# A change to a kernel

A Trainium2 kernel in Tile. Each change is traced through the code before it is run; then its result is given, and at the end why.

## The inputs

From the reference program:

~~~python
D_MODEL = 1024
BATCH = 1
SEQ = 2048
DEPTH = 2
GRID_W = 64
CTX_LEN = 256
D_CHUNK = D_MODEL // 4
D_ATTN = D_MODEL // 2
D_LRU = D_MODEL // 4
D_MIX = D_CHUNK + D_ATTN + D_LRU
CHUNK = 128
A_GROUPS = 4
A_GDIM = D_CHUNK // A_GROUPS
HEAD_DIM = 64
N_HEADS = D_ATTN // HEAD_DIM
N_KV_HEADS = N_HEADS // 4
GQA_GROUP = N_HEADS // N_KV_HEADS
D_KV = N_KV_HEADS * HEAD_DIM
Q_BLOCK = 128
ROPE_THETA = 10000.0
LRU_BLOCKS = 4
LRU_BDIM = D_LRU // LRU_BLOCKS
CONV_W = 4
LRU_C = 8.0
N_DIR = 2
IN_SPLITS = (D_CHUNK, D_CHUNK, D_CHUNK,
             D_ATTN, D_KV, D_KV, D_ATTN,
             D_LRU, D_LRU)
IN_OFFSETS = tuple(int(s) for s in np.cumsum(IN_SPLITS)[:-1])
D_IN = int(sum(IN_SPLITS))
ALPHA = (2.0 * DEPTH) ** 0.25
BETA = (8.0 * DEPTH) ** -0.25
LN_EPS = 1e-6
RMS_EPS = 1e-6
kernel_name = "hybrid_parallel_groups_dit_block"
_first_inputs = setup_inputs
_narrow_inputs = setup_inputs
~~~

The reference program's inputs, by name, type and shape:

~~~text
x: float32 [1, 2048, 1024]
c: float32 [1, 1024]
ctx: float32 [1, 256, 1024]
c_ctx: float32 [1024]
w_ada: float32 [2, 1024, 3072]
b_ada: float32 [2, 3072]
w_in: float32 [2, 1024, 2560]
a_norm_g: float32 [2, 256]
a_norm_b: float32 [2, 256]
a_ws: float32 [2, 4, 128, 128]
a_bs: float32 [2, 4, 128]
q_norm_g: float32 [2, 64]
k_norm_g: float32 [2, 64]
conv_w: float32 [2, 4, 256]
conv_b: float32 [2, 256]
lru_wr: float32 [2, 2, 4, 64, 64]
lru_br: float32 [2, 2, 256]
lru_wi: float32 [2, 2, 4, 64, 64]
lru_bi: float32 [2, 2, 256]
lru_lam: float32 [2, 2, 256]
w_o: float32 [2, 1024, 1024]
ln_g: float32 [2, 1024]
ln_b: float32 [2, 1024]
~~~

## The kernel

This version passes the check below. Parts that the changes do not touch are left out, as marked.

~~~python
import math
from contextlib import ExitStack
from types import SimpleNamespace
import concourse.bass as bass
import concourse.tile as tile
from concourse import mybir
from concourse._compat import with_exitstack
F32 = mybir.dt.float32
F16 = mybir.dt.float16
BF16 = mybir.dt.bfloat16
I32 = mybir.dt.int32
AF = mybir.ActivationFunctionType
OP = mybir.AluOpType
AX = mybir.AxisListType.X
PSUM = bass.MemoryType.PSUM
DRAM = bass.MemoryType.DRAM
D = 1024
KC = 8
SEQ = 2048
CTX = 256
TB = 256
NB = 1 + SEQ // TB
NKT = (CTX + SEQ) // 128
D_IN = 2560
ALPHA = (2.0 * 2) ** 0.25
LN_EPS = 1e-6
RMS_EPS = 1e-6
WS = 256.0
CS = 2.0 ** 6
HS = 0.5 / WS
GC = 0.044715
GT = math.sqrt(2.0 / math.pi)
def rows_bcast(src, n, parts=128):
    return bass.AP(tensor=src.tensor, offset=src.offset, ap=[[0, parts], [1, n]])
class Router:
    def __init__(self, open_pool, groups):
        self.by = {}
        for i, tags in enumerate(groups):
            pool = open_pool(i)
            for t in tags.split():
                self.by[t] = pool
    def tile(self, shape, dtype, name, tag=None, bufs=None):
        kw = {} if bufs is None else {"bufs": bufs}
        return self.by[tag or name].tile(shape, dtype, name=name, tag=tag or name, **kw)
# ... lines 45 to 50 left out
):
    nc = tc.nc
    DEPTH = w_in.shape[0]
    V, S, G, T = nc.vector, nc.scalar, nc.gpsimd, nc.tensor
    cst = ctx.enter_context(tc.tile_pool(name="cst", bufs=1))
    dr = ctx.enter_context(tc.tile_pool(name="dr", bufs=1, space=DRAM))
    idF = cst.tile([128, 128], F32, name="idF")
    idH = cst.tile([128, 128], F16, name="idH")
    nhalf = cst.tile([128, 32], F32, name="nhalf")
    vs = cst.tile([128, KC, 4], F16, name="vs")
    sel = cst.tile([4, 2], F32, name="sel")
    adaT = [[cst.tile([128, KC, 2], F32, name=f"adaT{l}{j}") for j in range(2)] for l in range(DEPTH)]
    gate_d = [dr.tile([2, D], F32, name=f"gate_d{l}") for l in range(DEPTH)]
    x1_d = dr.tile([SEQ, D], F32, name="x1_d")
    c1_d = dr.tile([CTX, D], F32, name="c1_d")
    KK = cst.tile([128, 2, NKT, 128], F16, name="KK")
    KB = cst.tile([65, 2, NKT, 128], F16, name="KB")
    VX = cst.tile([128, NKT, 2, 130], F16, name="VX")
    MZ = [cst.tile([128, 2, 65], F16, name=f"MZ{i}") for i in range(3)]
    def rsq(pool, dst, src, scale, eps, n):
        t = pool.tile([128, n], F32, name="rsq_t", tag=f"rsq{n}", bufs=2)
        G.tensor_scalar(t, src, scale, eps, op0=OP.mult, op1=OP.add)
        G.tensor_tensor(dst, t, nhalf[:, :n], op=OP.pow)
    def consts_late():
        V.memset(nhalf, -0.5)
        V.tensor_copy(idH, idF)
        V.memset(VX[:, :, :, 128:129], 1.0)
        for m in MZ:
            V.memset(m, 0.0)
        G.memset(KB[64:65], 1.0)
    def ada_start():
        with tc.tile_pool(name="c0", bufs=1) as p, tc.tile_pool(name="c0p", bufs=1, space=PSUM) as pp:
            craw = p.tile([16, 128], F32, name="craw")
# ... lines 84 to 86 left out
            for j in range(2):
                bt = p.tile([4, D], F32, name=f"bt{j}")
# ... lines 89 to 91 left out
            iot = p.tile([128, 128], I32, name="iot")
# ... lines 93 to 96 left out
            def load():
                j, k = len(ws) // KC, len(ws) % KC
                ws.append(p.tile([128, D], F32, name="wada", tag="wada", bufs=6))
                nc.sync.dma_start(ws[-1], w_ada[0, k * 128:(k + 1) * 128, j * D:(j + 1) * D])
            for _ in range(6):
                load()
            accs = [pp.tile([4, 2, 512], F32, name=f"acc{j}") for j in range(2)]
            rows = [bt.rearrange("p (a b) -> p a b", b=512) for bt in bts]
            def row(j, n):
                V.scalar_tensor_tensor(rows[j][:, n], accs[j][:, n], 1.0 / (CS * WS), rows[j][:, n],
                                       op0=OP.mult, op1=OP.add)
            def turn(j):
                tp = pp.tile([128, KC, 2], F32, name=f"tp{j}")
                for k in range(KC):
                    T.matmul(tp[:, k], rows[j][:, k // 4, k % 4 * 128:(k % 4 + 1) * 128], sel, start=True, stop=True)
                tps.append(tp)
            def split(i):
                w = ws[i].rearrange("p (a b) -> p a b", b=512)
                wh = p.tile([128, 2, 512], F16, name="wadh", tag="wadh", bufs=3)
                wl = p.tile([128, 2, 512], F16, name="wadl", tag="wadl", bufs=3)
                S.activation(wh, w, AF.Copy, scale=WS)
                V.scalar_tensor_tensor(wl, w, WS, wh, op0=OP.mult, op1=OP.subtract)
                if len(ws) < 2 * KC:
                    load()
                return wh, wl
            parts = [split(0)]
            S.activation(craw, craw, AF.Silu)
            cps = pp.tile([128, 2, KC], F32, name="cps")
            T.transpose(cps.rearrange("p i k -> p (i k)"), craw, idF[:16, :16])
            vcs = p.tile([128, KC, 2], F32, name="vcs")
# ... lines 127 to 148 left out
    GRP = {"uv": (0, 512), "ag": (512, 512), "kv": (1024, 512), "bg": (1536, 512), "cc": (2048, 512)}
    def load_w(l, g, pool, stage):
        c0, w = GRP[g]
        wh = pool.tile([128, KC, w], F16, name=f"wh_{g}")
        wl = pool.tile([128, KC, w], F16, name=f"wl_{g}")
# ... lines 154 to 163 left out
    def open_ahead(l):
        def op(i):
            return wst.enter_context(tc.tile_pool(name=f"pre{l}_{i}", bufs=1, side="right", reuse_waits="tile"))
        pre[l] = Router(op, ["wh_cc wl_cc", "xhp xlp",
                             "gqk gsw ang anb lwh lwl wsh wsl pc pch sp t0 t1 t2 t3"][:3])
    def setup(l, stile, ptile, q):
# ... lines 170 to 177 left out
        gqk = K.gqk = pool.tile([128, 2, 64], F32, "gqk")
        q.dma_start(gqk[:, 0], rows_bcast(q_norm_g[l], 64))
        q.dma_start(gqk[:, 1], rows_bcast(k_norm_g[l], 64))
        K.ang = pool.tile([128, 256], F32, "ang")
        q.dma_start(K.ang, rows_bcast(a_norm_g[l], 256))
        K.anb = pool.tile([128, 256], F32, "anb")
# ... lines 184 to 190 left out
        pc = K.pc = pool.tile([128, 26], F32, "pc")
        V.tensor_copy(pc, tps[:, 0:26])
        K.bs = pc[:, 22:26]
        K.pch = pool.tile([128, 8], F32, "pch")
# ... lines 195 to 197 left out
        gsw = K.gsw = pool.tile([128, 2, 2, 2, 16], F32, "gsw")
# ... lines 199 to 202 left out
        sp = K.sp = pool.tile([128, 4], F32, "sp")
        t0, t1, t2, t3 = (pool.tile([128, 4], F32, f"t{i}") for i in range(4))
# ... lines 205 to 207 left out
        V.tensor_scalar(t1, t0, 2.0, None, op0=OP.add)
        V.reciprocal(t1, t1)
        V.tensor_tensor(t1, t1, t0, op=OP.mult)
        V.tensor_tensor(t2, t1, t1, op=OP.mult)
# ... lines 212 to 217 left out
        V.tensor_tensor(t3, t3, t1, op=OP.mult)
        V.tensor_scalar(t3, t3, 2.0, None, op0=OP.mult)
        V.tensor_scalar(t0, pc[:, 0:4], -1.0, 0.0, op0=OP.mult, op1=OP.max)
        V.tensor_tensor(t3, t3, t0, op=OP.add)
        V.tensor_scalar(sp, t3, 8.0, None, op0=OP.mult)
# ... lines 223 to 225 left out
        wsh = K.wsh = pool.tile([128, 4, 128], F16, "wsh")
        V.tensor_copy(wsh.rearrange("p g q -> p (g q)"), wsp)
        wsl = K.wsl = pool.tile([128, 4, 128], F16, "wsl")
        V.tensor_tensor(wsl.rearrange("p g q -> p (g q)"), wsp, wsh.rearrange("p g q -> p (g q)"),
                        op=OP.subtract)
        lwh = K.lwh = pool.tile([128, 2, 2, 2, 128], F16, "lwh")
        lwl = K.lwl = pool.tile([128, 2, 2, 2, 128], F16, "lwl")
# ... lines 233 to 244 left out
    Wt = [{} for _ in range(DEPTH)]
    def pump(gens, n):
        while n and gens:
            try:
                next(gens[0])
                n -= 1
            except StopIteration:
                gens.pop(0)
    def layer(l):
        last = l == DEPTH - 1
        x_src = x[0] if l == 0 else x1_d
        c_src = ctxt[0] if l == 0 else c1_d
        x_dst = out[0] if last else x1_d
        QSd = [dr.tile([128, 8, TB], F16, name=f"QSd{l}_{b}") for b in range(NB)]
        SBd = [dr.tile([128, 2, 512], F32, name=f"SBd{l}_{b}") for b in range(NB)]
        YAd = [dr.tile([128, 2, 2, TB], F16, name=f"YAd{l}_{b}") for b in range(NB)]
        YCd = [dr.tile([128, 2, 2, TB], F16, name=f"YCd{l}_{b}") for b in range(NB)]
        LRd = [dr.tile([4, 128, 2, TB], F32, name=f"LRd{l}_{b}") for b in range(NB)]
        full = lambda b: b > 0 or not last
        ysc = lambda b: 2.0 ** -4 if b else 2.0 ** -8
        lp = lctx.enter_context(tc.tile_pool(name=f"lp{l}", bufs=1))
        hbl = [None, None]
        hbc = lp.tile([128, 2], F32, name="hbc")
        def z_phase():
            st = ExitStack()
            def op(i):
                return st.enter_context(tc.tile_pool(name=f"z{l}_{i}", bufs=1, reuse_waits="tile"))
            def pop(i):
                return st.enter_context(tc.tile_pool(name=f"zps{l}_{i}", bufs=1, space=PSUM, reuse_waits="tile"))
# ... lines 274 to 277 left out
            K = SET[l]
# ... lines 279 to 281 left out
            def stage():
                t = stg[cnt[0] % len(stg)]
                cnt[0] += 1
                return zp.tile([128, 512], F32, name="wf", tag=t, bufs=dep.get(t, 1))
            early = []
            def first_stage():
                if not early:
                    tag = "wl_kv" if cnt[0] else "wh_kv"
                    cnt[0] = 1 - cnt[0]
                    early.append(zp.tile([128, 4, 512], F32, name="wfe", tag=tag))
                    early.extend(early[0][:, i] for i in range(4))
                    early.pop(0)
                return early.pop(0)
            def ada_rest():
# ... lines 296 to 298 left out
                def ld(i):
                    l2, j, h, k = items[i]
                    ws.append(zp.tile([128, 512], F32, name="wga", tag="xm", bufs=2))
                    c0 = j * D + h * 512
                    nc.sync.dma_start(ws[-1], w_ada[l2, k * 128:(k + 1) * 128, c0:c0 + 512])
                def bias(l2, j, h):
                    row = zp.tile([4, 512], F32, name="grow", tag="grow")
                    V.memset(row, 0.0)
                    c0 = j * D + h * 512
                    nc.sync.dma_start(row[0:2], rows_bcast(b_ada[l2, c0:c0 + 512], 512, 2))
                    return row
                def fin(l2, j, h, row):
                    if j < 2:
                        tp = pp.tile([128, 4, 2], F32, name="gtr", tag="tr", bufs=2)
                        for k in range(4):
                            T.matmul(tp[:, k], row[:, k * 128:(k + 1) * 128], sel, start=True, stop=True)
                        V.tensor_scalar(adaT[l2][j][:, 4 * h:4 * h + 4], tp, float(j), None, op0=OP.add)
                    else:
                        ps = pp.tile([2, 512], F32, name="gsu", tag="tr", bufs=2)
                        T.matmul(ps, sel, row, start=True, stop=True)
                        V.tensor_copy(row[0:2], ps)
                        nc.sync.dma_start(gate_d[l2][:, h * 512:(h + 1) * 512], row[0:2])
                ld(0)
                yield
                for i in range(len(items) + 1):
# ... lines 324 to 326 left out
                    if i:
                        l2, j, h, k = items[i - 1]
                        w = parts.pop(0)
                        if k == 0:
                            acc = pp.tile([4, 512], F32, name="gtp", tag="zps", bufs=4)
# ... lines 332 to 338 left out
                    if i < len(items):
                        w = zp.tile([128, 2, 512], F16, name="wgh", tag="wgh")
# ... lines 341 to 348 left out
            W = Wt[l]
            rxb = [None] * NB
            hfl = [None, None]
            def lru(b):
                n = TB
                rx = rxb[b]
                xr = zp.tile([128, 2, n], F32, name="xr", tag="xr")
# ... lines 356 to 362 left out
                xrh = zp.tile([128, 2, n], F16, name="xrh", tag="xrh")
                V.tensor_copy(xrh, xr)
                xrl = zp.tile([128, 2, n], F16, name="xrl", tag="xrl")
# ... lines 366 to 368 left out
                rr = zp.tile([128, 2, 2, n], F32, name="gt0", tag="gt0")
                iv = []
                for d in range(2):
                    ig = zp.tile([128, 2, n], F32, name="gt1", tag="gt1", bufs=2)
                    for gi in range(2):
                        ps = pp.tile([128, 2, n], F32, name="gps", tag="zc", bufs=2)
# ... lines 375 to 391 left out
                av = zp.tile([128, 2, 2, n], F32, name="lra", tag="lra")
                S.activation(av, rr, AF.Exp, scale=-1.0)
                for d in range(2):
                    th = zp.tile([128, 2, n], F32, name="th", tag="th")
# ... lines 396 to 399 left out
                for d in range(2):
                    a, bx = av[:, d], iv[d]
                    G.tensor_tensor(bx, rr[:, d], bx, op=OP.mult)
                    if d == 0:
                        h = rr[:, 0]
                        hc = zp.tile([128, 2], F32, name="hc", tag="hc", bufs=2)
# ... lines 406 to 425 left out
            IW = 1.0 / WS
# ... lines 427 to 429 left out
            def start(g):
                if next(g, 0) is None:
                    side.append(g)
            def tick():
                pump(late, 2 if l else 4)
                for g in list(side):
                    if next(g, 0) == 0:
                        side.remove(g)
            def prep(b):
# ... lines 439 to 441 left out
                def xload(h):
                    for t in range(2):
                        xt = zp.tile([128, 512], F32, name="xn", tag="xn", bufs=4 if l == 0 else 2)
                        nc.sync.dma_start(xt, src[t * 128:(t + 1) * 128, h * 512:(h + 1) * 512])
                        xn[t, h] = xt
                xload(0)
                yield
                xh = zp.tile([128, KC, n], F16, name="xh", tag="xh", bufs=2)
                xl = zp.tile([128, KC, n], F16, name="xl", tag="xl", bufs=2)
                if l == 0:
                    yield
                for k2 in range(KC // 2):
# ... lines 454 to 456 left out
                    tr = pp.tile([128, 2, n], F32, name="tr", tag="tr", bufs=2)
                    xm = zp.tile([128, 2, n], F32, name="xm", tag="xm", bufs=2)
# ... lines 459 to 470 left out
            def nat(xT_b, t, g, c0=0):
# ... lines 472 to 474 left out
                ps = pp.tile([128, 512], F32, name="zps", tag="zps", bufs=4)
                ts = slice(t * 128, (t + 1) * 128)
                for k in range(KC):
# ... lines 478 to 480 left out
                    if t:
                        pump(fm, 1)
                    if k == 4:
                        pump(rest, 1)
                return ps
            def gmlp(b, uv, sag):
                mv = zp.tile([128, 2, 2], F32, name="mv", tag="mv")
                for t in range(2):
                    s6 = zp.tile([128, 6], F32, name="s6", tag="s6", bufs=2)
                    V.bn_stats(s6, uv[:, t, 256:512])
                    V.bn_aggr(mv[:, t], s6)
                rv = zp.tile([128, 2], F32, name="rv", tag="rv")
# ... lines 493 to 499 left out
                vhl = zp.tile([128, 2, 2, 256], F16, name="vhl", tag="vhl")
# ... lines 501 to 506 left out
                ga = pp.tile([128, 4, 2, 64], F32, name="ga", tag="zps", bufs=4)
# ... lines 508 to 518 left out
                yt = pp.tile([128, 2, n], F32, name="yt", tag="tr", bufs=2)
# ... lines 520 to 522 left out
                ya = zp.tile([128, 2, 2, n], F16, name="ya", tag="vhl")
# ... lines 524 to 526 left out
            def heads(b, qk, ss):
                h0 = 0 if full(b) else 8
                nh = 10 - h0
                rs = zp.tile([128, 2, 10], F32, name="rs", tag="rs")
                rt = zp.tile([128, 2, 10], F32, name="rt", tag="rt")
# ... lines 532 to 534 left out
                if full(b):
                    QS = zp.tile([128, 8, n], F16, name="QS", tag="QS")
                kcs, qcs = [], []
                for t in range(2):
# ... lines 539 to 541 left out
                    t1 = zp.tile([128, 10, 64], F32, name="t1", tag="t1")
# ... lines 543 to 546 left out
                    else:
                        rp = zp.tile([128, 2, 64], F32, name="rp", tag="rp")
                        r0 = (b - 1) * TB + t * 128
                        nc.sync.dma_start(rp, rope[r0:r0 + 128])
                        ct = zp.tile([128, 2, 64], F32, name="ct", tag="ct")
                        G.tensor_tensor(ct, rp[:, 0:1].to_broadcast([128, 2, 64]), K.gqk, op=OP.mult)
                        sn = zp.tile([128, 2, 64], F32, name="sn", tag="sn")
                        G.tensor_tensor(sn, rp[:, 1:2].to_broadcast([128, 2, 64]),
                                        K.gsw.rearrange("p a h s f -> p a (h s f)"), op=OP.mult)
                        t2 = zp.tile([128, 10, 64], F32, name="t2", tag="t2")
# ... lines 557 to 567 left out
                    kc = zp.tile([128, 2, 3, 64], F16, name="kc", tag="kc", bufs=2)
# ... lines 569 to 571 left out
                    if full(b):
                        qc = zp.tile([128, 8, 2, 64], F16, name="qc", tag="qc", bufs=2)
# ... lines 574 to 576 left out
                yield
                if b < NB - 1:
                    yield
                for t in range(2):
# ... lines 581 to 584 left out
                    kp = pp.tile([128, 2, 2, 128], F16, name="kp", tag="tr", bufs=2)
# ... lines 586 to 590 left out
                    if full(b):
                        qp = pp.tile([128, 8, 128], F16, name="qp", tag="tr", bufs=2)
# ... lines 593 to 595 left out
                if full(b):
                    nc.sync.dma_start(QSd[b], QS)
                if b == NB - 1:
                    fm.append(first_max(QS))
            def first_max(QS):
                keys = KK[:, 0].rearrange("p a b -> p (a b)")
                zm = zp.tile([128, 2, 5], F32, name="zm", tag="zm")
                nk = CTX + SEQ
                for i in range((nk + 511) // 512):
                    k0 = 512 * i
                    w = min(512, nk - k0)
                    for t in range(2):
                        yield
                        ps = pp.tile([128, 512], F32, name="zms", tag="tr", bufs=2)
# ... lines 610 to 612 left out
            def block(b, bi):
                xh, xl = xTb = xT.pop(b)
                if bi + 1 < NB and border[bi + 1] not in queued:
                    queue(bi + 1)
                rx = zp.tile([128, 2, n + 3], F32, name="rx", tag="rx", bufs=2)
                rxb[b] = rx
                qk = [zp.tile([128, 10, 64], F32, name=f"qk{t}", tag="qk", bufs=2) for t in range(2)]
                ss = zp.tile([128, 2, 10], F32, name="ss", tag="ss")
                sag = None
                def conv_in(cc):
                    wh, wl = W["cc"]
                    ps = pp.tile([128, n], F32, name="cps", tag="zc", bufs=2)
                    cs = slice(cc * 128, (cc + 1) * 128)
                    for k in range(KC):
                        T.matmul(ps, wh[:, k, cs], xh[:, k], start=(k == 0), stop=False)
                        T.matmul(ps, wh[:, k, cs], xl[:, k], start=False, stop=False)
                        T.matmul(ps, wl[:, k, cs], xh[:, k], start=False, stop=(k == KC - 1))
                        if k == 4:
                            pump(rest, 1)
                    return ps
                def sec_rx():
# ... lines 634 to 638 left out
                    else:
                        V.tensor_copy(rx[:, :, 0:2], rxb[b - 1][:, :, n:n + 2])
                        V.tensor_copy(rxb[b - 1][:, :, n + 2:n + 3], rx[:, :, 2:3])
                    if b == 0 or b == NB - 1:
                        V.memset(rx[:, :, n + 2:n + 3], 0.0)
                    if bi == 1:
                        pump(sets, 100)
                        start(lru(0))
                    if b >= 2 and (bi != 2 or full(0)):
                        start(lru(b - 1))
                    tick()
                def sec_rg():
                    sg = zp.tile([128, 2, n], F32, name="sg", tag="sbg")
                    for cc in range(2):
                        if cc and b == NB - 1:
                            pump(hd, 1)
                        ps = conv_in(2 + cc)
                        S.activation(sg[:, cc], ps, AF.Tanh, scale=HS)
                        V.scalar_tensor_tensor(sg[:, cc], sg[:, cc], 1.0, ps, op0=OP.add, op1=OP.mult)
                    nc.sync.dma_start(LRd[b][1], sg)
                    tick()
                def sec_ag():
                    nonlocal sag
                    sag = zp.tile([128, 2, 256], F32, name="sag", tag="sag", bufs=2)
                    for t in range(2):
                        ps = nat(xTb, t, "ag")
                        S.activation(sag[:, t], ps[:, 0:256], AF.Tanh, scale=HS)
                        V.scalar_tensor_tensor(sag[:, t], sag[:, t], 1.0, ps[:, 0:256], op0=OP.add, op1=OP.mult)
                        S.copy(qk[t][:, 0:4].rearrange("p a b -> p (a b)"), ps[:, 256:512])
                        tick()
                    if bi == 2 and not full(0):
                        start(lru(b - 1))
                def sec_kv():
                    pump(late, 100)
                    h0 = 0 if full(b) else 8
                    for t in range(2):
# ... lines 675 to 683 left out
                        sq = zp.tile([128, 10, 64], F32, name="sq", tag="t1")
# ... lines 685 to 690 left out
                def sec_uv():
                    uv = zp.tile([128, 2, 512], F32, name="uv", tag="uv")
                    for t in range(2):
                        ps = nat(xTb, t, "uv")
                        S.activation(uv[:, t], ps, AF.Square, scale=IW * math.sqrt(GC))
                        V.scalar_tensor_tensor(uv[:, t], uv[:, t], 1.0, ps, op0=OP.add, op1=OP.mult)
                        S.activation(uv[:, t], uv[:, t], AF.Tanh, scale=IW * GT)
                        V.scalar_tensor_tensor(uv[:, t], uv[:, t], 1.0, ps, op0=OP.add, op1=OP.mult)
                        tick()
                    start(gmlp(b, uv, sag))
                    if b == NB - 1:
                        start(lru(b))
                def sec_bg():
                    for t in range(2):
                        sbg = zp.tile([128, 512], F32, name="sbg", tag="th" if t and b < NB - 1 and (full(0) or bi != 2) else "sbg")
                        ps = nat(xTb, t, "bg")
                        S.activation(sbg, ps, AF.Tanh, scale=HS)
                        V.scalar_tensor_tensor(sbg, sbg, 1.0, ps, op0=OP.add, op1=OP.mult)
                        nc.sync.dma_start(SBd[b][:, t], sbg)
                        tick()
                if not full(b):
                    todo = (sec_rx, sec_kv)
                elif b < NB - 1:
                    todo = (sec_rx, sec_rg, sec_ag, sec_kv, sec_uv, sec_bg)
                else:
                    todo = (sec_rx, sec_ag, sec_kv, sec_uv, sec_rg, sec_bg)
                for sec in todo:
                    sec()
            queued = set()
            def queue(*bis):
                def chain():
                    for i in bis:
                        for _ in prep(border[i]):
                            yield
                queued.update(border[i] for i in bis)
                start(chain())
            border = list(range(NB)) if full(0) else [1, 0] + list(range(2, NB))
            with tc.manual_schedule(engines={nc.tensor.engine}):
                if border[0] in xpre:
                    xT[border[0]] = xpre.pop(border[0])
                else:
                    pump([prep(border[0])], 100)
                if l == 0:
                    pump([load_w(l, "cc", pre[l], stage)], 100)
                    sets.append(setup(l, lambda sh, dt, nm: zp.tile(sh, dt, nm, tag="xm", bufs=2),
                                      lambda sh, dt, nm: pp.tile(sh, dt, nm, tag="tr", bufs=2), nc.scalar))
# ... lines 737 to 739 left out
                if l == 0:
                    pump(late, 14)
                    start(sets[0])
                else:
                    pump(late, 8 + 2)
                for bi, b in enumerate(border):
                    if l == 0 and bi == 1:
                        rest.append(ada_rest())
                    block(b, bi)
                    while bi + 1 < NB and border[bi + 1] not in xT:
                        tick()
                while side:
                    tick()
                pump(fm, 100)
                pump(rest, 1000)
            st.close()
        def att_phase():
            st = ExitStack()
            def op(i):
                return st.enter_context(tc.tile_pool(name=f"a{l}_{i}", bufs=1, reuse_waits="tile"))
            def pop(i):
                return st.enter_context(tc.tile_pool(name=f"aps{l}_{i}", bufs=1, space=PSUM, reuse_waits="tile"))
# ... lines 762 to 764 left out
            OH = p.tile([128, KC, D], F16, name="OH")
            OL = p.tile([128, KC, D], F16, name="OL")
            gB = p.tile([128, 2, D], F32, name="gB")
            lng = p.tile([128, D], F32, name="lng")
            lnb = p.tile([128, D], F32, name="lnb")
            PE, DV, PO = range(3)
            vt = [0.0, 0.0, 0.0]
            def use(e, cost):
                vt[e] = max(vt[e], vt[PE]) + cost
            def less_busy(cv, cg, bias=0.0):
                v = max(vt[DV], vt[PE]) + cv + bias <= max(vt[PO], vt[PE]) + cg
                use(DV if v else PO, cv if v else cg)
                return V if v else G
            def lru_back(p):
                items = [(b, cc) for b in ([0] if full(0) else []) + list(range(NB - 1, 0, -1)) for cc in range(2)]
                lrs = {}
                def ld(b, cc):
                    lr = lrs[b, cc] = p.tile([128, 4, TB], F32, name="lr", tag="lr", bufs=3)
                    na = 4 if b else 3
                    nc.sync.dma_start(lr[:, 0:na], LRd[b][0:na, :, cc].rearrange("a p t -> p a t"))
                ld(*items[0])
                ld(*items[1])
                n, hbs, ycs = len(items), {}, {}
                yield
                yield
                for i in range(n + 3):
                    if 0 <= i - 3:
                        b, cc = items[i - 3]
                        hb, yc = hbs.pop((b, cc)), ycs.pop((b, cc))
                        V.scalar_tensor_tensor(yc[:, 1], hb, ysc(b) * HS, yc[:, 0], op0=OP.mult, op1=OP.subtract)
                        use(DV, 0.33)
                        nc.sync.dma_start(YCd[b][:, :, cc], yc)
                    if 0 <= i - 2 < n:
                        b, cc = items[i - 2]
                        yc = ycs[b, cc] = p.tile([128, 2, TB], F16, name="yc", tag="yc", bufs=4)
                        S.activation(yc[:, 0], hbs[b, cc], AF.Copy, scale=ysc(b) * HS)
                    if 0 <= i - 1 < n:
                        b, cc = items[i - 1]
                        lr, hb = lrs.pop((b, cc)), hbs[b, cc]
                        G.tensor_tensor(hb, lr[:, 0], hb if b else lr[:, 2], op=OP.add)
                        G.tensor_tensor(hb, hb, lr[:, 1], op=OP.mult)
                        use(PO, 1.4)
                    if i + 2 < n:
                        ld(*items[i + 2])
                    if i < n:
                        b, cc = items[i]
                        lr = lrs[b, cc]
                        hb = hbs[b, cc] = p.tile([128, TB], F32, name="hb", tag="hb", bufs=4)
                        if b:
                            V.tensor_tensor_scan(hb[:, ::-1], lr[:, 2, ::-1], lr[:, 3, ::-1], hbl[cc],
                                                 op0=OP.mult, op1=OP.add)
                            if b > 1:
                                hc = p.tile([128, 1], F32, name="hbk", tag=f"hbk{cc}", bufs=2)
                                V.tensor_copy(hc, hb[:, 0:1])
                                hbl[cc] = hc
                            use(DV, 0.4)
                    yield
            def wo_prep():
                wfs = {}
                def ld(k):
                    wfs[k] = p.tile([128, D], F32, name="wof", tag="xw", bufs=2)
                    nc.sync.dma_start(wfs[k], w_o[l, k * 128:(k + 1) * 128])
                ld(0)
                ld(1)
                for _ in range(6):
                    yield
                for k in range(KC):
                    S.activation(OH[:, k], wfs[k], AF.Copy, scale=WS)
                    yield
                    for q in range(2):
                        qs = slice(q * 512, (q + 1) * 512)
                        V.scalar_tensor_tensor(OL[:, k, qs], wfs[k][:, qs], WS, OH[:, k, qs], op0=OP.mult, op1=OP.subtract)
                        use(DV, 0.6)
                        yield
                    if k + 2 < KC:
                        ld(k + 2)
                    if k == 2:
                        nc.sync.dma_start(gB[:, 0], rows_bcast(gate_d[l][0], D))
                    if k == 3 and full(0):
                        nc.sync.dma_start(gB[:, 1], rows_bcast(gate_d[l][1], D))
                    if k == 4:
                        nc.sync.dma_start(lng, rows_bcast(ln_g[l], D))
                    if k == 5:
                        nc.sync.dma_start(lnb, rows_bcast(ln_b[l], D))
                G.tensor_scalar(gB[:, 0], gB[:, 0], 2.0 ** -4, 1.0, op0=OP.mult, op1=OP.mult)
                use(PO, 1.0)
            cuts = (0, 0, 1, 2, 4, 6, 8, 8)
            units = []
            for b in range(NB - 1, 0, -1) if last else (8, 7, 6, 1, 2, 3, 4, 5):
                for h in range(8):
                    units.append((b, h))
                    if b == 1 and full(0):
                        units += [(0, i) for i in range(cuts[h], cuts[min(h + 1, 7)])]
            blk, sbs, yas = {}, {}, {}
            def load(b):
                QS = p.tile([128, 8, TB], F16, name="aQS", tag="aQS", bufs=2)
                nc.sync.dma_start(QS, QSd[b])
                QB = p.tile([65, 8, TB], F16, name="aQB", tag="aQB", bufs=2)
                nc.sync.dma_start(QB[0:64], QSd[b][0:64])
                blk[b] = (QS, QB)
            def load_sb(b):
                sb = p.tile([128, 2, 512], F32, name="asb", tag="asb", bufs=2)
                nc.sync.dma_start(sb, SBd[b])
                sbs[b] = sb
            def load_ya(b):
                ya = p.tile([128, 2, 2, TB], F16, name="aya", tag="aya", bufs=2)
                nc.sync.dma_start(ya, YAd[b])
                yc = p.tile([128, 2, 2, TB], F16, name="ayc", tag="ayc", bufs=2)
                nc.sync.dma_start(yc, YCd[b])
                yas[b] = (ya, yc)
            def maxp(u):
                b, h = units[u]
                QS, QB = blk[b]
                kv = h // 4
                nk = CTX + SEQ if b else CTX
                mz = MZ[u % 3]
                for t in range(2 if u else 0):
                    pm = p.tile([128, 5], F32, name="pm", tag="pm", bufs=4)
                    i = 0
                    for k0 in range(0, nk, 512):
                        w = min(512, nk - k0)
                        ps = pp.tile([128, 512], F32, name="sps", tag="sps", bufs=3)
# ... lines 887 to 898 left out
                mp = pp.tile([65, TB], F32, name="mp", tag="sps", bufs=3)
# ... lines 900 to 902 left out
            def prep_ahead(l2, b, pool):
                xh = pool.tile([128, KC, TB], F16, name="xhp")
                xl = pool.tile([128, KC, TB], F16, name="xlp")
                for t in range(2):
                    ts = slice(t * 128, (t + 1) * 128)
                    xt = p.tile([128, D], F32, name="pxn", tag="pxn")
# ... lines 909 to 912 left out
                    for q in range(2):
                        tr = pp.tile([128, 4, 128], F32, name="ptr", tag="sps", bufs=3)
                        xm = p.tile([128, 4, 128], F32, name="pxm", tag="pxm")
# ... lines 916 to 924 left out
                        G.tensor_scalar(xh[:, ks, ts], xm, 1.0, 1.0, op0=OP.mult, op1=OP.mult)
                        use(PO, 0.5)
                        yield
                        V.tensor_tensor(xl[:, ks, ts], xm, xh[:, ks, ts], op=OP.subtract)
                        use(DV, 0.6)
                        yield
                xpre[b] = (xh, xl)
            def load_w_ahead(l2, g, pool):
                c0, w = GRP[g]
                wh = pool.tile([128, KC, w], F16, name=f"wh_{g}")
                wl = pool.tile([128, KC, w], F16, name=f"wl_{g}")
                Wt[l2][g] = (wh, wl)
                ws = {}
                def ld(k):
                    ws[k] = p.tile([128, 512], F32, name="wfp", tag="wad", bufs=3)
                    nc.sync.dma_start(ws[k], w_in[l2, k * 128:(k + 1) * 128, c0:c0 + w])
                ld(0)
                ld(1)
                for k in range(KC):
                    if k + 2 < KC:
                        ld(k + 2)
                    yield
                    yield
                    S.activation(wh[:, k], ws[k], AF.Copy, scale=WS)
                    yield
                    V.scalar_tensor_tensor(wl[:, k], ws[k], WS, wh[:, k], op0=OP.mult, op1=OP.subtract)
                    use(DV, 0.6)
            yBs, pvs, pls, exps = {}, {}, {}, []
            wos, lnq, outs, done = [], [], [], set()
            tail = [0]
            def scores(u, j):
                b, h = units[u]
                QS, QB = blk[b]
                kv = h // 4
                if j == 0 and h == 0:
                    load_sb(b)
                ps = pp.tile([128, 2, TB], F32, name="stp", tag="stp", bufs=2)
                for i in range(2):
                    kt = 2 * j + i
                    T.matmul(ps[:, i], KK[:, kv, kt], QS[:, h], start=True, stop=False)
                    T.matmul(ps[:, i], KB[:, kv, kt], QB[:, h], start=False, stop=True)
                use(PE, 0.44)
                P = p.tile([128, 2, TB], F32, name="P", tag="P", bufs=PB)
                S.activation(P, ps, AF.Exp)
                exps.append((u, j, P))
            def low():
                u, j, P = exps.pop(0)
                Ph = P.bitcast(BF16).rearrange("p i (t c) -> p i t c", c=2)[:, :, :, 1]
                Pl = p.tile([128, 2, TB], F16, name="Pl", tag="Pl", bufs=PB - 1)
                less_busy(0.6, 1.23, 0.5).tensor_tensor(Pl, P, Ph, op=OP.subtract)
                pls[u, j] = (Ph, Pl)
            def attend(u, j):
                b, h = units[u]
                kv = h // 4
                npr = NKT // 2 if b else 1
                if j == 0:
                    pvs[u] = pp.tile([128, 2, 130], F32, name="pv", tag="pv" if b else "sps", bufs=2 if b else 3)
                pv = pvs[u]
                Ph, Pl = pls.pop((u, j))
                for i in range(2):
                    kt = 2 * j + i
                    for t in range(2):
                        ts = slice(t * 128, (t + 1) * 128)
                        first = j == 0 and i == 0 and t == 0
                        end = j == npr - 1 and i == 1 and t == 1
                        T.matmul(pv[:, t, 0:129], Ph[:, i, ts], VX[:, kt, kv, 0:129], start=first,
                                 stop=False, skip_group_check=True)
                        T.matmul(pv[:, t, 64:129], Pl[:, i, ts], VX[:, kt, kv, 64:129], start=False,
                                 stop=end, skip_group_check=True)
                use(PE, 0.35)
                if j == npr - 1:
                    outs.append(head_out(u))
            def head_out(u):
                b, h = units[u]
                pv = pvs.pop(u)
                ol = p.tile([128, 2, 64], F32, name="ol", tag="ol", bufs=2)
# ... lines 1001 to 1003 left out
                if h == 0:
                    yBs[b] = p.tile([128, 2, 512], F32, name="yB", tag="yB", bufs=2)
                yB = yBs[b]
                rc = p.tile([128, 2], F32, name="rc", tag="rc", bufs=2)
# ... lines 1008 to 1011 left out
                    V.scalar_tensor_tensor(yB[:, t, hs], ol[:, t], rc[:, t:t + 1], sb[:, t, hs],
                                           op0=OP.mult, op1=OP.mult)
                use(DV, 0.7)
                if h == 7:
                    outs.append(mix_t(b))
            def mix_t(b):
                yB = yBs.pop(b)
                blk.pop(b)
                sbs.pop(b)
                yt = p.tile([128, 2, 4, TB], F16, name="yt", tag="yt", bufs=2)
                for _ in range(4):
                    yield
                for c2 in range(2):
                    ps = pp.tile([128, 2, TB], F32, name="ytp", tag="sps", bufs=3)
                    for i in range(2):
                        for t in range(2):
                            cc = 2 * c2 + i
                            T.transpose(ps[:, i, t * 128:(t + 1) * 128], yB[:, t, cc * 128:(cc + 1) * 128], idF)
                    use(PE, 0.44)
                    cs = slice(2 * c2, 2 * c2 + 2)
                    S.activation(yt[:, 0, cs], ps, AF.Copy, scale=ysc(b) * HS)
                    V.scalar_tensor_tensor(yt[:, 1, cs], ps, ysc(b) * HS, yt[:, 0, cs], op0=OP.mult, op1=OP.subtract)
                    use(DV, 0.6)
                    if not c2:
                        yield
                        yield
                wos.append(wo(b, yt))
            def wo(b, yt):
                load_ya(b)
                ya, yc = yas.pop(b)
                ci = 0 if b else 1
                src = x_src[(b - 1) * TB:b * TB] if b else c_src
                dst = x_dst[(b - 1) * TB:b * TB] if b else c1_d
                def ptile(shape, name):
                    if not tail[0]:
                        return pp.tile(shape, F32, name=name, tag="mm", bufs=1)
                    tail[0] += 1
                    return pp.tile(shape, F32, name=name, tag="sps", bufs=3)
                xts = []
                for t in range(2):
                    xt = p.tile([128, D], F32, name="xt", tag="xw", bufs=2)
                    nc.sync.dma_start(xt, src[t * 128:(t + 1) * 128])
                    xts.append(xt)
                for _ in range(3):
                    yield
                def chunk(hl, k, ts):
                    if k < 2:
                        return ya[:, hl, k, ts]
                    if k < 6:
                        return yt[:, hl, k - 2, ts]
                    return yc[:, hl, k - 6, ts]
                for t in range(2):
                    ts = slice(t * 128, (t + 1) * 128)
                    xt = xts[t]
                    while len(lnq) > 1:
                        yield
                    r = p.tile([128, D], F32, name="r", tag="r", bufs=2)
                    st6 = p.tile([128, 2, 6], F32, name="st6", tag="st6", bufs=2)
                    for nh in range(2):
                        ns = slice(nh * 512, (nh + 1) * 512)
                        ps = ptile([128, 512], "wops")
                        for k in (2, 3, 4, 5, 0, 1, 6, 7):
                            T.matmul(ps, chunk(0, k, ts), OH[:, k, ns], start=(k == 2), stop=False)
                            T.matmul(ps, chunk(0, k, ts), OL[:, k, ns], start=False, stop=False)
                            T.matmul(ps, chunk(1, k, ts), OH[:, k, ns], start=False, stop=(k == 7))
                            use(PE, 0.65)
                            yield
                        V.tensor_tensor(r[:, ns], ps, gB[:, ci, ns], op=OP.mult)
                        yield
                        V.scalar_tensor_tensor(r[:, ns], xt[:, ns], ALPHA, r[:, ns], op0=OP.mult, op1=OP.add)
                        use(DV, 1.2)
                        yield
                        V.bn_stats(st6[:, nh], r[:, ns])
                        use(DV, 0.6)
                        yield
                    lnq.append(affine(b, t, r, st6, dst[ts]))
            def affine(b, t, r, st6, dst):
                mv = p.tile([128, 2], F32, name="amv", tag="amv", bufs=2)
                V.bn_aggr(mv, st6)
                use(DV, 0.1)
                yield
                rv = p.tile([128, 1], F32, name="arv", tag="arv", bufs=2)
                rsq(p, rv, mv[:, 1:2], 1.0, LN_EPS, 1)
                use(PO, 0.7)
                yield
                yield
                nm = p.tile([128, 1], F32, name="anm", tag="anm", bufs=2)
                V.tensor_scalar(nm, mv[:, 0:1], rv, -1.0, op0=OP.mult, op1=OP.mult)
                use(DV, 0.13)
                yield
                for q in range(4):
                    qs = slice(q * 256, (q + 1) * 256)
                    S.activation(r[:, qs], r[:, qs], AF.Identity, bias=nm, scale=rv)
                    yield
                    e = V if tail[0] else less_busy(0.4, 0.79)
                    e.tensor_tensor(r[:, qs], r[:, qs], lng[:, qs], op=OP.mult)
                    yield
                    e = V if tail[0] else less_busy(0.4, 0.79)
                    e.tensor_tensor(r[:, qs], r[:, qs], lnb[:, qs], op=OP.add)
                    if tail[0]:
                        nc.sync.dma_start(dst[:, qs], r[:, qs])
                    yield
                if not tail[0]:
                    nc.sync.dma_start(dst, r)
                if t:
                    done.add(b)
            LAG = 4
            s0 = 136
            PB = 6
            steps = [(u, j) for u, (b, h) in enumerate(units) for j in range(NKT // 2 if b else 1)]
            mx = [maxp(u) for u in range(len(units))]
            def upto(u):
                while len(units) - len(mx) <= u and mx:
                    try:
                        next(mx[0])
                    except StopIteration:
                        mx.pop(0)
            class Rate:
                def __init__(self, rate):
                    self.rate, self.due = rate, 0.0
                def __call__(self, gens):
                    self.due += self.rate
                    n = int(self.due)
                    self.due -= n
                    pump(gens, n)
            loads = {}
            seq = [b for u, (b, h) in enumerate(units) if h == 0]
            for b, nb in zip(seq, seq[1:]):
                if b:
                    loads[(units.index((b, 0)), 3) if nb == 0 else (units.index((b, 2)), 0)] = nb
                else:
# ... lines 1143 to 1147 left out
            for u, (b, h) in enumerate(units):
                total += 14 if b else 7
                need[u] = total + 1
            pumped, due = need[0], 0.0
            def pace(s):
                nonlocal pumped, due
                u0 = steps[s][0]
                rate = 0.0
                for u in range(u0 + 1, min(u0 + 5, len(units))):
                    rate = max(rate, (need[u] - pumped) / max(begin[u] - 2 - s, 1))
                due += rate
                n = int(due)
                due -= n
                pumped += n
                return n
            rights = ExitStack()
            lrp = rights.enter_context(tc.tile_pool(name=f"lr{l}", bufs=1, side="right", reuse_waits="tile"))
            def ahead():
                while backs or 1 not in done:
                    yield
                rights.close()
                open_ahead(l + 1)
                for g in (prep_ahead(l + 1, 1, pre[l + 1]), load_w_ahead(l + 1, "cc", pre[l + 1]),
                          setup(l + 1, lambda sh, dt, nm: p.tile(sh, dt, nm, tag="wad", bufs=3),
                                lambda sh, dt, nm: pp.tile(sh, dt, nm, tag="sps", bufs=3), nc.sync)):
                    for a in g:
                        yield
            backs, preps, later = [lru_back(lrp)], [wo_prep()], [] if last else [ahead()]
            rwo, rln, rback, rprep, rlater = (Rate(x) for x in (0.8, 0.5, 0.13, 0.35, 0.8))
            with tc.manual_schedule(engines={nc.tensor.engine, nc.vector.engine, nc.scalar.engine,
                                             nc.gpsimd.engine}):
                load(units[0][0])
                pump(backs, 1)
                upto(0)
                for s in range(len(steps) + LAG):
                    if s < len(steps):
                        u, j = steps[s]
                        if j == 0:
                            upto(u)
                        if steps[s] in loads:
                            load(loads[steps[s]])
                        scores(u, j)
                        more = pace(s)
                        if more:
                            pump(mx, 1)
                    else:
                        more = 0
                    for g in list(outs):
                        pump([g], 1)
                    outs[:] = [g for g in outs if g.gi_frame is not None]
                    if len(exps) > 1 or s >= len(steps):
                        if exps:
                            low()
                    if s >= LAG:
                        attend(*steps[s - LAG])
                    if more > 1:
                        pump(mx, more - 1)
                    if not preps:
                        rwo(wos)
                        if len(wos) > 1:
                            rwo(wos)
                    rln(lnq)
                    if len(lnq) > 1:
                        rln(lnq)
                    rback(backs)
                    rprep(preps)
                    if s == s0:
                        pump(preps, 1000)
                    if s == 260:
                        pump(backs, 1000)
                    if s > s0:
                        rlater(later)
                pump(outs, 100)
                pump(later, 10000)
                tail[0] = 1
                while wos or lnq:
                    pump(wos, 1)
                    pump(lnq, 1)
            rights.close()
            st.close()
# ... lines 1228 to 1231 left out
    SET = [SimpleNamespace() for _ in range(DEPTH)]
# ... lines 1233 to 1240 left out
_INS = ['x', 'c', 'ctx', 'c_ctx', 'w_ada', 'b_ada', 'w_in', 'a_norm_g', 'a_norm_b', 'a_ws', 'a_bs',
        'q_norm_g', 'k_norm_g', 'conv_w', 'conv_b', 'lru_wr', 'lru_br', 'lru_wi', 'lru_bi', 'lru_lam',
        'w_o', 'ln_g', 'ln_b']
_OUTS = [((1, 2048, 1024), 'float32')]
def rope_table(n=SEQ, grid_w=64, theta=10000.0, nf=16):
    import numpy as np
    pos = np.arange(n)
    inv = np.power(np.float32(theta), -np.arange(nf, dtype=np.float32) / np.float32(nf)).astype(np.float32)
    tab = np.zeros((n, 2, 2, 2, nf), np.float32)
    for half, idx in enumerate((pos // grid_w, pos % grid_w)):
        ang = idx.astype(np.float32)[:, None] * inv
        co, si = np.cos(ang), np.sin(ang)
        tab[:, 0, half, 0], tab[:, 0, half, 1] = co, co
        tab[:, 1, half, 0], tab[:, 1, half, 1] = -si, si
    return tab.reshape(n, 2, 64)
def kernel(**inputs):
# ... lines 1257 to 1263 left out
    for name in _INS + ["rope"]:
        a = rope_table() if name == "rope" else _np.ascontiguousarray(inputs[name])
        arrays[f"in_{name}_dram"] = a
        args.append(nc.dram_tensor(f"in_{name}_dram", a.shape, _mybir.dt.from_np(a.dtype), kind="ExternalInput").ap())
    for i, (shape, dtype) in enumerate(_OUTS):
        dt = _mybir.dt.from_np(_np.dtype(dtype))
        args.append(nc.dram_tensor(f"out_{i}_dram", shape, dt, kind="ExternalOutput").ap())
# ... lines 1271 to 1275 left out
~~~

## The check

Each version is built for the chip and then run in the instruction-level simulator with its race detector on. The run must end, and the outputs must be finite and agree with the reference within bounds. A version can fail by a data race, a semaphore race, a deadlock, NaN or inf, wrong values, a read of memory that it has not written, or a refusal by the build. The simulator fills memory that was never written with NaN and refuses most reads of bytes that still belong to an earlier tile. Tile gives a tile its slot at its first write; tiles of one tag take their slots in the order in which the code first writes them, while other ready work may be reordered; a deadlock over slots is found when the kernel is built. The race detector takes semaphore waits and drains, with what follows from them, as order. Queue order serves between TensorE's matmuls and transposes, except in the row-tile case below; on another engine it does not order a compute instruction's write after an earlier compute instruction's read, whatever the distance. It also counts as data races, when nothing orders them, two engines on one PSUM bank and 32-partition quadrant, reads included; two matmuls from different row tiles of one tiling mode into one bank and quadrant; and two Pool instructions in which different Q7 cores both read or both write the same 16 partitions, the cores being counted from each operand's start partition. A wait on an engine's compute instruction covers its earlier compute instructions. Most reads of SBUF or PSUM bytes last written under another tensor's name are refused, padding included.

## Change 1, to the kernel above

~~~diff
--- before.py
+++ after.py
@@ -794,6 +794,8 @@
                         V.scalar_tensor_tensor(yc[:, 1], hb, ysc(b) * HS, yc[:, 0], op0=OP.mult, op1=OP.subtract)
                         use(DV, 0.33)
                         nc.sync.dma_start(YCd[b][:, :, cc], yc)
+                        if cc:
+                            stored.add(b)
                     if 0 <= i - 2 < n:
                         b, cc = items[i - 2]
                         yc = ycs[b, cc] = p.tile([128, 2, TB], F16, name="yc", tag="yc", bufs=4)
@@ -850,7 +852,7 @@
                 use(PO, 1.0)
             cuts = (0, 0, 1, 2, 4, 6, 8, 8)
             units = []
-            for b in range(NB - 1, 0, -1) if last else (8, 7, 6, 1, 2, 3, 4, 5):
+            for b in range(NB - 1, 0, -1) if last else (8, 7, 6, 5, 1, 2, 3, 4):
                 for h in range(8):
                     units.append((b, h))
                     if b == 1 and full(0):
@@ -950,7 +952,7 @@
                     V.scalar_tensor_tensor(wl[:, k], ws[k], WS, wh[:, k], op0=OP.mult, op1=OP.subtract)
                     use(DV, 0.6)
             yBs, pvs, pls, exps = {}, {}, {}, []
-            wos, lnq, outs, done = [], [], [], set()
+            wos, lnq, outs, done, stored = [], [], [], set(), set()
             tail = [0]
             def scores(u, j):
                 b, h = units[u]
@@ -1037,6 +1039,8 @@
                         yield
                 wos.append(wo(b, yt))
             def wo(b, yt):
+                while b not in stored:
+                    pump(backs, 1)
                 load_ya(b)
                 ya, yc = yas.pop(b)
                 ci = 0 if b else 1
@@ -1099,19 +1103,20 @@
                 V.tensor_scalar(nm, mv[:, 0:1], rv, -1.0, op0=OP.mult, op1=OP.mult)
                 use(DV, 0.13)
                 yield
+                end = tail[0]
                 for q in range(4):
                     qs = slice(q * 256, (q + 1) * 256)
                     S.activation(r[:, qs], r[:, qs], AF.Identity, bias=nm, scale=rv)
                     yield
-                    e = V if tail[0] else less_busy(0.4, 0.79)
+                    e = V if end else less_busy(0.4, 0.79)
                     e.tensor_tensor(r[:, qs], r[:, qs], lng[:, qs], op=OP.mult)
                     yield
-                    e = V if tail[0] else less_busy(0.4, 0.79)
+                    e = V if end else less_busy(0.4, 0.79)
                     e.tensor_tensor(r[:, qs], r[:, qs], lnb[:, qs], op=OP.add)
-                    if tail[0]:
+                    if end:
                         nc.sync.dma_start(dst[:, qs], r[:, qs])
                     yield
-                if not tail[0]:
+                if not end:
                     nc.sync.dma_start(dst, r)
                 if t:
                     done.add(b)
~~~

### Trace

1. The hunks, in order.
   - `lru_back`: after the store to `YCd[b][:, :, cc]`, adds `if cc: stored.add(b)`. Build-time set, no buffer.
   - `units`: layer 0 order goes from 8,7,6,1,2,3,4,5 to 8,7,6,5,1,2,3,4. It affects `aQS`, `aQB`, `asb`, `yB`, `sps`, and the time at which `1 in done`.
   - The state line gains `stored`, a second `set()`.
   - `wo`: `while b not in stored: pump(backs, 1)` ahead of `load_ya(b)`. It may emit `lr`, `hb`, `hbk`, `yc` work and `YCd` stores earlier.
   - `affine`: `tail[0]` is read once into `end`, which selects the engine for the two `tensor_tensor` calls and the form of the store of `r`.

2. Names. `stored` is assigned in `att_phase` after `def lru_back` but before `backs, preps, later = [lru_back(lrp)], ...`, and no generator body runs until `pump(backs, 1)`. `wo` reads `backs` as a closure, as `ahead` does, and runs only in the step loop or the tail loop. `end` inside `affine` is local and separate from the `end` in `attend`. No unbound name.

3. Does `stored` mean that both halves of `YCd[b]` have been traced? `items` lists cc 0 then cc 1 for each b, and item i-3 is stored at trip i. For layer 0, n = 18: items 0,1 are b=0, 2,3 are b=8, down to 16,17 for b=1. Block 0 enters the set at trip 4, block 8 at trip 6, block 1 at trip 20. `nc.sync.dma_start(YCd[b][:, :, cc], yc)` comes before `stored.add(b)` in the same trip, and cc=0 was stored one trip earlier. So `load_ya` reads a DRAM tile whose writers are already traced, and Tile derives the wait.

4. Can the new while loop spin for ever? `pump` with an empty list returns at once, so a b that is never stored would hang the build. The loop `for i in range(n + 3)` reaches i = 20, where i-3 = 17 is the last item. In layer 1, `full(0)` is false: items hold only 8..1 (n = 16) and units hold only 8..1. Every b that `wo` can receive is in `items`. The loop ends.

5. Is there re-entry into a running generator? `wo` is run by `rwo(wos)` or `pump(wos, 1)`, and it pumps `backs`, whose body never touches `wos`. `backs` is otherwise pumped once before the loop, by `rback` and at s == 260, outside `wo`. No "generator already executing".

6. Does the guard fire at all? Trip i is the (i+3)th pump: one before the loop, then 0.13 per step. `wo_prep` has 6 + 8·3 = 30 yields at 0.35, so `preps` empties near s = 89, and only then does `wo` run. By then about 12 pumps have run, trip 9, so items 0..6 are stored: blocks 0, 8 and 7. Block 8's `wo` passes without pumping. Block 5 needs trip 12, the 15th pump, near s = 108; its `wo` comes after s = 288. All 21 trips are through by the 23rd pump, near s = 170. The guard therefore does nothing on this rate, and if it did fire it would emit the same instructions in the same order, earlier.

7. Order and block loads. New `seq` is 8,7,6,5,1,0,2,3,4. Pairs (8,7), (7,6), (6,5), (5,1) load at the start of head 2 of the first. Pair (1,0) loads at (index(1,0), 3). The pair (0,2) falls in the branch at lines 1143 to 1147, which is left out; its two inputs, b=0 and nb=2, are the same as before. Slots of `aQS` (2): load(0) is traced 3 steps into block 1 while 5 and 1 hold the slots. It takes 5's slot, whose last `scores` reads were traced at the last step of (5,7), and `maxp` for those units was completed by `upto(u)`. Before the change the same slot came from 6. No cycle.

8. Does `maxp` run into an unloaded block? `pace` looks at `range(u0 + 1, min(u0 + 5, ...))`. Blocks 7, 6, 5, 1, 3 and 4 are loaded at their predecessor's head 2, six units ahead; block 0 is loaded at (1,0), j = 3, two units ahead of (0,0). Around block 1 the unit list is (1,0),(1,1),(0,0),(1,2),(0,1),... as `cuts` gives; it is only shifted by 72 steps. The start of `pumped` drift lies at u = 0, and three blocks of 14 parts per 9 steps stand before it in the old order, four in the new. The body of `maxp` and lines 1143 to 1147 are partly left out; what is printed gives no new early access to `blk[0]`.

9. Other two-slot tags at the seam: `asb` and `yB` for 5, 1, 0. `load_sb(0)` occurs at (0,0), 18 steps into block 1; `head_out` of (5,7) is queued at step +LAG = 4 after that block's last `attend` and pumped every step, so 5's last reads of `sb` are traced first. `mix_t(5)` then has 4 + 2 yields at one per step, so its `yB` reads are traced about 12 steps in, before `yB` for 0 is first written. Closed.

10. Is block 1 done in time for `ahead`? That generator spins on `while backs or 1 not in done: yield`. If block 1 were still undone at `pump(later, 10000)`, the 10000 yields would be spent, `xpre[1]` would be missing, and `pre` unopened. Steps: 72 per full block, block 1 with block 0 interleaved 72 + 8 = 80, total 584, loop of 588. Block 1's last unit ends at s = 4·72 + 80 = 368 instead of 296. `attend` +4, `head_out` and `mix_t` about 10, so `wo(1)` is queued near 382. One `wo` has 3 + 2·2·11 = 47 yields, plus any wait on `lnq`. At 0.8 per step that is 59 steps, below 72, so no backlog builds from 8,7,6,5; block 0's `wo` is queued near 350 and the rate doubles while two wait. `wo(1)` thus ends by about 470. An `affine` has about 16 yields at 0.5, about 32 steps: block 1 joins `done` near 500, some 80 steps before the end.

11. What of the remaining `later` work? About 80·0.8 yields run inside the loop, the rest in `pump(later, 10000)` after `pump(outs, 100)`. `ahead` first calls `rights.close()` with `backs` empty since s ≈ 170, so no `lr` or `hb` access is traced into a closed pool. `prep_ahead` loads x1_d of block 1 after `done.add(1)`, which comes after the store of `r` is traced. `sps` is met by fewer competing generators than before, since `mx` and `outs` are finished. Parts of `prep_ahead` and `setup` are left out. No store of x1_d is skipped: blocks 2, 3, 4 finish in the loop or the tail loop, before layer 1 is traced.

12. `affine` across the tail switch. With the old text, quarters begun under `tail[0] == 0` and ended under 1 would miss their stores. With `end`, either all four quarters are stored by `dst[:, qs]`, or one `nc.sync.dma_start(dst, r)` after the last add covers all 1024 columns. When `end` is 0 in the tail, `less_busy` may choose G: operands `r`, `lng`, `lnb` are F32 SBUF tiles, which the Trainium skill allows Pool; none is in PSUM. `tail[0]` grows in `ptile`, but `end` stays fixed. `done.add(b)` still follows the store. Exactly one full cover of `dst`.

13. Changed `vt` timing can move `Pl` and `affine` adds between V and G. Every operand is an SBUF tile and Tile emits the waits; all start at partition 0, so Pool's cores keep their own 16 partitions.

14. Weighing. No fault was found. The riskiest access is the layer-0 hand-over of block 1 to `ahead`, now 72 steps later; it is closed by `while backs or 1 not in done` being met near s = 500 of 588. Next is `load_ya` against `YCd`, closed by `while b not in stored`. The residual risk is in the left-out lines of `maxp` and the load table. The forecast is a pass.

Verdict before the run: it passes the check (chance of passing: 87 in 100).

### Result

The version passed the check.

## Why change 1 passed

A near version produced NaN or inf:

~~~text
NonfiniteError: x1_d_71 has 65536 nan elements, 100%
~~~

From that version to this one:

~~~diff
--- before.py
+++ after.py
@@ -1104,17 +1104,18 @@
                 use(DV, 0.13)
                 yield
+                end = tail[0]
                 for q in range(4):
                     qs = slice(q * 256, (q + 1) * 256)
                     S.activation(r[:, qs], r[:, qs], AF.Identity, bias=nm, scale=rv)
                     yield
-                    e = V if tail[0] else less_busy(0.4, 0.79)
+                    e = V if end else less_busy(0.4, 0.79)
                     e.tensor_tensor(r[:, qs], r[:, qs], lng[:, qs], op=OP.mult)
                     yield
-                    e = V if tail[0] else less_busy(0.4, 0.79)
+                    e = V if end else less_busy(0.4, 0.79)
                     e.tensor_tensor(r[:, qs], r[:, qs], lnb[:, qs], op=OP.add)
-                    if tail[0]:
+                    if end:
                         nc.sync.dma_start(dst[:, qs], r[:, qs])
                     yield
-                if not tail[0]:
+                if not end:
                     nc.sync.dma_start(dst, r)
                 if t:
@@ -1178,5 +1179,5 @@
                         yield
             backs, preps, later = [lru_back(lrp)], [wo_prep()], [] if last else [ahead()]
-            rwo, rln, rback, rprep, rlater = (Rate(x) for x in (0.7, 0.5, 0.13, 0.35, 0.8))
+            rwo, rln, rback, rprep, rlater = (Rate(x) for x in (0.8, 0.5, 0.13, 0.35, 0.8))
             with tc.manual_schedule(engines={nc.tensor.engine, nc.vector.engine, nc.scalar.engine,
                                              nc.gpsimd.engine}):
~~~

The easiest break is an `affine` generator that is still running when `tail[0] = 1` executes.

In the near version the per-quarter store stood under `if tail[0]:` and the whole-row store under `if not tail[0]:`, and each was read at its own moment. Quarters passed before the switch store nothing. After the switch the closing `nc.sync.dma_start(dst, r)` is skipped as well, so those columns of `x1_d` are never written.

The message fits: 65536 = 128 x 512, the size of the `xload` read `src[t * 128:(t + 1) * 128, h * 512:(h + 1) * 512]`, all NaN. A whole half row, at least two quarters, was lost. The message does not name the `affine` call; the first half of block 3 is likely, since it runs close to the end of the 588 steps.

`end = tail[0]`, read once before the quarter loop, makes the choice fixed: either four `dst[:, qs]` stores or one store of `r`. Either way `dst` is covered for any rate.

The kernel before the change had the same split test. Only its timing, with rate 0.8, kept the switch from falling between quarters with stores lost. The rule comes from the code and the message: in the simulator a read of never-written float32 DRAM gives NaN.

On a chip. No chip run of this version is shown, and a pass in the simulator leaves that open.

The trace in hindsight. The forecast was right. Step 12 decided it: it sees that a switch inside `affine` costs stores, and that `end` gives "Exactly one full cover of `dst`". Its wording of the old fault is off: a quarter begun under 0 whose `if tail[0]:` is reached under 1 is stored. The lost quarters are those tested under 0 in an `affine` whose closing `if not tail[0]:` is reached under 1.

Step 10 is false in one figure: "block 0's `wo` is queued near 350". The last step of unit (0,7) is s = 349, its `attend` is at s = 353, and the six yields of `mix_t` follow, so about 360 or later. The conclusion holds, since block 1 still finishes well before 584.

The pass settles the doubts over the new order in steps 7 and 8, which rested on left-out lines of `maxp` and the load table. Step 9's timing of `head_out` rested partly on left-out lines too, and it misplaces the start: `head_out` is queued inside the block's last `attend`, which runs `LAG` = 4 steps after the last `scores`, not 4 steps after that `attend`. Step 11's "since `mx` and `outs` are finished" holds only for the work after the loop; the part of `later` that runs inside it, from about s = 500, shares `sps` with the generators of blocks 3 and 4. Neither slip changes the forecast.

To carry over. When a generator tests a mutable phase flag at several resumptions to choose between partial stores and one final store, check a switch between those tests; the choice should be taken once, before the first part.
